# A change to a kernel

A Trainium2 kernel in Tile for eight cores. Each change is traced through the code before it is run; then its result is given, and at the end why.

## The inputs

From the reference program:

~~~python
D_MODEL = 1024
BATCH = 1
SEQ = 1024
DEPTH = 1
CHUNK = 64
HEAD_DIM = 64
N_HEADS_SB = 8
N_HEADS_FOX = 8
D_SB = N_HEADS_SB * HEAD_DIM
D_FOX = N_HEADS_FOX * HEAD_DIM
D_FF = 4 * D_MODEL
Q_BLOCK = 128
N_IN = 3 * D_SB + 3 * D_FOX + N_HEADS_FOX
N_MOD = 6
EPS = 1e-6
kernel_name = "hybrid_stickbreak_forgetting_adaln_block"
_drawn_inputs = setup_float32
def setup_float32(seed: int = 0) -> dict:
    key = jax.random.key(0)
    ks = jax.random.split(key, 20)
    f32 = jnp.float32
    nrm = lambda k, shape, s: (jax.random.normal(k, shape, f32) * s)
    D = D_MODEL
    return {
        "x": nrm(ks[0], (BATCH, SEQ, D), 1.0),
        "c": nrm(ks[1], (BATCH, D), 1.0),
        "w_ada": nrm(ks[2], (DEPTH, D, N_MOD * D), 0.2 * D ** -0.5),
        "b_ada": nrm(ks[3], (DEPTH, N_MOD * D), 0.02),
        "g_mix": 1.0 + nrm(ks[4], (DEPTH, D), 0.02),
        "w_in": nrm(ks[5], (DEPTH, D, N_IN), D ** -0.5),
        "b_f": 3.0 + nrm(ks[6], (DEPTH, N_HEADS_FOX), 0.5),
        "w_gate": nrm(ks[7], (DEPTH, D, 2 * D), D ** -0.5),
        "b_gate": nrm(ks[8], (DEPTH, 2 * D), 0.02),
        "w_out_sb": nrm(ks[9], (DEPTH, D_SB, D), D_SB ** -0.5),
        "w_out_fox": nrm(ks[10], (DEPTH, D_FOX, D), D_FOX ** -0.5),
        "w_o": nrm(ks[11], (DEPTH, D, D), D ** -0.5),
        "g_mlp": 1.0 + nrm(ks[12], (DEPTH, D), 0.02),
        "w_ff1": nrm(ks[13], (DEPTH, D, D_FF), D ** -0.5),
        "b_ff1": nrm(ks[14], (DEPTH, D_FF), 0.02),
        "w_ff2": nrm(ks[15], (DEPTH, D_FF, D), D_FF ** -0.5),
        "b_ff2": nrm(ks[16], (DEPTH, D), 0.02),
        "g_final": 1.0 + nrm(ks[17], (D,), 0.02),
    }
def setup_float32(seed=0):
    import zlib
    import numpy as np
    out = dict(_drawn_inputs(seed))
    spreads = {}
    factors = {'g_mix': 8.0,
     'b_f': 5.929,
     'b_gate': 21.994,
     'g_mlp': 8.0,
     'b_ff1': 8.0,
     'b_ff2': 200.0,
     'g_final': 24.266}
    for name, (base, spread) in spreads.items():
        noise = np.random.default_rng([zlib.crc32(name.encode()), seed]).standard_normal(out[name].shape)
        drawn = base * np.exp(spread * noise) if base else spread * noise
        out[name] = __import__('jax').numpy.asarray(drawn.astype(out[name].dtype))
    for name, factor in factors.items():
        out[name] = (out[name] * factor).astype(out[name].dtype)
    return out
def setup_inputs():
    return {k: jnp.asarray(v).astype(jnp.bfloat16) for k, v in setup_float32(0).items()}
~~~

## The kernel

This version passes the check below.

~~~python
import concourse.bass as bass
from concourse import mybir
from concourse.libnrt import PhysicalAddress, get_dma_mask_from_physical, logical_to_physical_core_id
ALL = ("core_a", "core_b", "hbm")
BF = mybir.dt.bfloat16
F32 = mybir.dt.float32
HF = mybir.dt.float16
ACT = mybir.ActivationFunctionType
OP = mybir.AluOpType
AX = mybir.AxisListType
NEG = -1.0e30
EPS = 1e-6
ASC = 64.0
def input_shard_spec():
    return {
        "x": (None, ALL, None),
        "c": (None, ALL),
        "w_ada": (None, ALL, None),
        "b_f": (None, ALL),
    }
def kernel(tc, ins, outs):
    from contextlib import ExitStack
    nc = tc.nc
    rg = [list(range(8))]
    pid = nc.sync.partition_id()
    V, S, G, T = nc.vector, nc.scalar, nc.gpsimd, nc.tensor
    nosync = mybir.DependencyInfo(mybir.DependencyClass.NoSync, mybir.DependencyReason.DATA)
    sync = mybir.DependencyInfo(mybir.DependencyClass.Sync, mybir.DependencyReason.DATA)
    def after(later, earlier):
        for a in later:
            for b in earlier:
                tc.add_manual_dep(a.ins, b.ins.name, nosync, reason="order")
    ctx = ExitStack()
    with ctx:
        cst = ctx.enter_context(tc.sbuf_pool(name="cst", bufs=1))
        wk = ctx.enter_context(tc.sbuf_pool(name="wk", bufs=3))
        wp = ctx.enter_context(tc.sbuf_pool(name="wp", bufs=19))
        ps = ctx.enter_context(tc.psum_pool(name="ps", bufs=8))
        def psb(dt=F32, name="pt"):
            return ps.tile([128, 512 if dt == F32 else 1024], dt, name=name, tag="ps")
        def gather(out, in_):
            with tc.collective(replica_groups=rg, shared_outs=[out], sems=1) as cc:
                inc = cc.remote_dma_broadcast_einops(out, in_, remote_sem=cc.sems[0], repeat="R p f -> S p R f")
                cc.wait_inc(cc.sems[0], inc, acquire=[out])
        xs = cst.tile([128, 1024], BF, name="xs")
        wada = cst.tile([128, 6144], BF, name="wada", tag="B12")
        cvec = cst.tile([128, 1], BF, name="cvec")
        vrA = cst.tile([56, 128], BF, name="vrA")
        vrB = cst.tile([42, 128], BF, name="vrB")
        def vrow(t, r, nm, n, eng):
            return eng.dma_start(out=t[r:r + n, :], in_=ins[nm][0].rearrange("(a p) -> a p", p=128))
        warm = cst.tile([128, 1], F32, name="warm")
        V.memset(warm[:], 0.0)
        S.activation(warm[:], warm[:], ACT.Sqrt)
        nc.sync.dma_start(out=xs[:], in_=ins["x"][0])
        nc.scalar.dma_start(out=wada[:, 1024:2048], in_=ins["w_ada"][0, :, 1024:2048])
        vrow(vrA, 8, "b_ada", 48, nc.scalar)
        vrow(vrA, 0, "g_mix", 8, nc.scalar)
        nc.scalar.dma_start(out=cvec[:], in_=ins["c"].rearrange("a p -> p a"))
        win = cst.tile([128, 8, 385], BF, name="win", tag="C6")
        wsrc = ins["w_in"][0].rearrange("(a p) n -> p a n", p=128)
        def win_load(slot, t):
            if slot == 6:
                return nc.sync.dma_start(out=win[:, :, 384:385], in_=wsrc[:, :, bass.ds(pid + 3072, 1)])
            return nc.sync.dma_start(out=win[:, :, slot * 64:slot * 64 + 64], in_=wsrc[:, :, bass.ds(pid * 64 + t * 512, 64)])
        for slot, t in ((0, 0), (1, 3), (2, 1), (3, 4)):
            win_load(slot, t)
        zer = cst.tile([128, 512], HF, name="zer")
        V.memset(zer[:], 0.0)
        def tri(name, dt, fill, pattern, cm, op, inv):
            t = cst.tile([128, 128], dt, name=name)
            V.memset(t[:], inv)
            G.affine_select(out=t[:], in_=t[:], pattern=[[pattern, 128]], compare_op=op, fill=fill, base=0, channel_multiplier=cm)
            return t
        ident = tri("ident", BF, 1.0, 1, -1, OP.not_equal, 0.0)
        identh = tri("identh", HF, 1.0, 1, -1, OP.not_equal, 0.0)
        triS = tri("triS", BF, 0.0, -1, 1, OP.is_gt, -1.0)
        triC = tri("triC", BF, 0.0, 1, -1, OP.is_ge, -1.0)
        cumF = tri("cumF", F32, 0.0, 1, -1, OP.is_ge, 1.0)
        mk_qk = tri("mk_qk", BF, NEG, -1, 1, OP.is_ge, 0.0)
        mk_kq = tri("mk_kq", BF, NEG, 1, -1, OP.is_ge, 0.0)
        bmask = cst.tile([24, 8], F32, name="bmask")
        V.memset(bmask[:], 1.0)
        G.affine_select(out=bmask[:], in_=bmask[:], pattern=[[-3, 8]], compare_op=OP.is_ge, fill=0.0, base=0, channel_multiplier=1)
        G.affine_select(out=bmask[:], in_=bmask[:], pattern=[[3, 8]], compare_op=OP.is_ge, fill=0.0, base=2, channel_multiplier=-1)
        def keep_warm(n, behind=None):
            p = psb()
            for _ in range(n):
                m = T.matmul(p[:], zer[:, 0:128], zer[:], start=True, stop=True)
                if behind:
                    after([m], [behind])
            return m
        kw = keep_warm(8)
        vp = psb(BF)
        vt = T.transpose(vp[:, 0:56], vrA[:], ident[0:56, 0:56])
        after([vt], [kw])
        vcA = cst.tile([128, 56], F32, name="vcA")
        V.tensor_scalar(vcA[:, 8:56], vp[:, 8:56], 0.125, None, OP.mult)
        V.tensor_scalar(vcA[:, 16:24], vcA[:, 16:24], 0.125, None, OP.add)
        V.tensor_copy(vcA[:, 0:8], vp[:, 0:8])
        V.tensor_scalar(vcA[:, 40:48], vcA[:, 40:48], 0.125, None, OP.add)
        gmixc = vcA[:, 0:8]
        badac = vcA[:, 8:56]
        parts = {}
        def ada_part(lo, hi, nm, behind=None):
            n = hi - lo
            p = psb()
            for t in range(lo, hi):
                m = T.matmul(p[:, t - lo:t - lo + 1], wada[:, t * 128:t * 128 + 128], cvec[:], start=True, stop=True)
                if behind:
                    after([m], [behind])
            part = cst.tile([128, n], F32, name="adp" + nm)
            parts[nm] = V.tensor_tensor(part[:], p[:, 0:n], badac[:, lo:hi], OP.add)
            return part
        def ada_sum(gat, n, nm):
            res = cst.tile([128, n], F32, name="adr" + nm)
            V.tensor_reduce(res[:], gat[:].rearrange("p r c -> p c r"), AX.X, OP.add)
            return res
        sq = wk.tile([128, 1024], F32, name="sq", tag="big", bufs=2)
        ssx = cst.tile([128, 2], F32, name="ssx")
        rx = cst.tile([128, 1], F32, name="rx")
        S.activation(sq[:, 0:512], xs[:, 0:512], ACT.Square, accum_out=ssx[:, 0:1])
        V.scalar_tensor_tensor(sq[:, 512:1024], xs[:, 512:1024], 1.0, xs[:, 512:1024], OP.mult, OP.mult, accum_out=ssx[:, 1:2])
        V.tensor_scalar(ssx[:, 1:2], ssx[:, 1:2], 1.0 / 1024, EPS, OP.mult, OP.add)
        rxs = S.activation(rx[:], ssx[:, 0:1], ACT.Sqrt, bias=ssx[:, 1:2], scale=1.0 / 1024)
        V.reciprocal(rx[:], rx[:])
        dgx = cst.tile([128, 128], HF, name="dgx")
        dgx_op = V.tensor_scalar(dgx[:], identh[:], rx[:], None, OP.mult)
        part_sc = ada_part(8, 16, "sc")
        hall = [cst.tile([128, 8, 4, 128], HF, name=f"hall{g}", tag=f"A8{g}") for g in range(2)]
        hown = [cst.tile([128, 2, 128], HF, name=f"hown{g}") for g in range(4)]
        hcp = []
        for g in range(4):
            hp = psb()
            for j in range(2):
                kk = g * 2 + j
                T.matmul(hp[:, j * 128:j * 128 + 128], xs[:, kk * 128:kk * 128 + 128], dgx[:], start=True, stop=True)
            hcp.append((S.copy if g % 2 else V.tensor_copy)(hown[g][:].rearrange("p a b -> p (a b)"), hp[:, 0:256]))
        softw = S.activation(warm[:], warm[:], ACT.Softplus)
        after([softw], hcp)
        tc.add_manual_dep(nc.sync.dma_start(out=wada[:, 0:1024], in_=ins["w_ada"][0, :, 0:1024]).ins, hcp[0].ins.name, sync, reason="gate")
        keep_warm(7)
        gsc = cst.tile([128, 8, 8], F32, name="gsc")
        gsh = cst.tile([128, 8, 8], F32, name="gsh")
        hq = [hall[g // 2][:, :, g % 2 * 2:g % 2 * 2 + 2, :] for g in range(4)]
        ctx1 = ExitStack()
        cc = ctx1.enter_context(tc.collective(replica_groups=rg, shared_outs=[gsc[:], hall[0][:], hall[1][:], gsh[:]], sems=6))
        isc = cc.remote_dma_broadcast_einops(gsc[:], part_sc[:], remote_sem=cc.sems[4], repeat="R p f -> S p R f")
        incs = [cc.remote_dma_broadcast_einops(hq[g], hown[g][:], remote_sem=cc.sems[g], repeat="R p k f -> S p R k f") for g in range(4)]
        cc.wait_inc(cc.sems[4], isc, acquire=[gsc[:]])
        A1 = cst.tile([128, 8], F32, name="A1")
        V.tensor_tensor(A1[:], ada_sum(gsc, 8, "sc")[:], gmixc, OP.mult)
        wqk = wp.tile([128, 8, 256], HF, name="wqk", tag="w")
        wv = cst.tile([128, 8, 129], HF, name="wv", tag="I4")
        for k in range(8):
            last_hv = V.tensor_scalar(wqk[:, k, :], win[:, k, 0:256], A1[:, k:k + 1], None, OP.mult)
        for a in ((4, 2), (5, 5), (6, 0)):
            tc.add_manual_dep(win_load(*a).ins, last_hv.ins.name, sync, reason="gate")
        cc.wait_inc(cc.sems[0], incs[0], acquire=[hq[0]])
        cc.wait_inc(cc.sems[1], incs[1], acquire=[hq[1]])
        def hx(k):
            return hall[k // 4][:, :, k % 4, :]
        pv = [psb() for _ in range(3)]
        pq = [psb() for _ in range(2)]
        pk = [psb() for _ in range(2)]
        def proj_qk(g, w):
            for h in range(2):
                for k in range(g * 2, g * 2 + 2):
                    m = T.matmul((pq, pk)[w][h][:], wqk[:, k, w * 128:w * 128 + 128], hx(k)[:, h * 4:h * 4 + 4, :], start=(k == 0), stop=(k == 7))
            return m
        for g in range(2):
            proj_qk(g, 0)
            mm1 = proj_qk(g, 1)
        cc.wait_inc(cc.sems[2], incs[2], acquire=[hq[2]])
        part_sh = ada_part(0, 8, "sh", mm1)
        proj_qk(2, 0)
        proj_qk(2, 1)
        ish = cc.remote_dma_broadcast_einops(gsh[:], part_sh[:], remote_sem=cc.sems[5], repeat="R p f -> S p R f")
        cc.wait_inc(cc.sems[3], incs[3], acquire=[hq[3]])
        cc.wait_inc(cc.sems[5], ish, acquire=[gsh[:]])
        ctx1.close()
        B1 = ada_sum(gsh, 8, "sh")
        B1h = cst.tile([128, 8], HF, name="B1h")
        V.tensor_copy(B1h[:], B1[:])
        gt1 = cst.tile([1, 1], HF, name="gt1")
        gate_h = parts["sh"]
        def gated(d, g):
            tc.add_manual_dep(d.ins, g.ins.name, sync, reason="gate")
            return d
        chain = []
        def load(dst, src, g=None, last=True):
            d = gated(nc.sync.dma_start(out=dst, in_=src), g or gate_h)
            if len(chain) >= 3:
                gated(d, chain[-3])
            if last:
                chain.append(d)
            return d
        def stream(shape, srcs, name, g=None):
            t = wp.tile(shape, BF, name=name, tag="w")
            pieces = srcs(t)
            for i, (dst, src) in enumerate(pieces):
                load(dst, src, g, i == len(pieces) - 1)
            return t
        def kcols(nm, k0, nk, c0, ncol, g=None):
            src = ins[nm][0].rearrange("(a p) n -> p a n", p=128)[:, k0:k0 + nk, c0:c0 + ncol]
            return stream([128, nk, ncol], lambda t: [(t[:], src)], f"{nm}_{k0}_{c0}", g)
        for r, nm, n in ((0, "g_mlp", 8), (8, "b_ff1", 32)):
            gated(vrow(vrB, r, nm, n, nc.sync), gate_h)
        gated(nc.sync.dma_start(out=vrB[40:42, :], in_=ins["b_gate"][0].rearrange("(a p) -> a p", p=128)[bass.ds(pid * 2, 2), :]), gate_h)
        bfb = cst.tile([128, 1], BF, name="bfb")
        load(bfb[:], ins["b_f"][0:1, :].to_broadcast([128, 1]))
        wg = wp.tile([128, 8, 256], BF, name="wg", tag="w")
        load(wg[:], ins["w_gate"][0].rearrange("(a p) n -> p a n", p=128)[:, :, bass.ds(pid * 256, 256)])
        load(wada[:, 2048:6144], ins["w_ada"][0, :, 2048:6144])
        wout = []
        for i in range(4):
            cs = slice(i * 256, i * 256 + 256)
            wout.append(stream([128, 8, 256], lambda t: [
                (t[0:64], ins["w_out_sb"][0].rearrange("(r d) n -> d r n", d=64)[:, :, cs]),
                (t[64:128], ins["w_out_fox"][0].rearrange("(r d) n -> d r n", d=64)[:, :, cs])], f"wout{i}"))
        wo = [kcols("w_o", 0, 8, i * 256, 256) for i in range(4)]
        b2b = cst.tile([128, 1024], BF, name="b2b")
        load(b2b[:], ins["b_ff2"][0:1, :].to_broadcast([128, 1024]))
        gfb = cst.tile([128, 1024], BF, name="gfb")
        load(gfb[:], ins["g_final"][:].unsqueeze(0).to_broadcast([128, 1024]))
        w1 = [kcols("w_ff1", 0, 8, i * 256, 256) for i in range(8)]
        ms = []
        ones = cst.tile([128, 128], BF, name="ones")
        ms.append(V.memset(ones[:], 1.0))
        onesh = cst.tile([128, 128], HF, name="onesh")
        ms.append(V.memset(onesh[:], 1.0))
        onesf = cst.tile([128, 128], F32, name="onesf")
        ms.append(V.memset(onesf[:], 1.0))
        qs = cst.tile([128, 1024], HF, name="qs", tag="E2")
        KS = cst.tile([128, 1024], HF, name="KS", tag="H2")
        qf = cst.tile([128, 1024], HF, name="qf", tag="F2")
        kf = cst.tile([128, 1024], HF, name="kf", tag="G2")
        ms.append(V.memset(qf[96:128, :], 0.0))
        ms.append(V.memset(qf[64:96, :], ASC))
        ms.append(V.memset(kf[64:96, :], 0.0))
        ms.append(V.memset(kf[96:128, :], ASC))
        vf = cst.tile([128, 8, 65], HF, name="vf")
        ms.append(V.memset(vf[:], 1.0))
        zero8 = cst.tile([128, 8], F32, name="zero8")
        ms.append(V.memset(zero8[:], 0.0))
        after(ms, [last_hv])
        vs = cst.tile([128, 8, 64], HF, name="vs")
        fraw = cst.tile([128, 8], F32, name="fraw")
        bff = cst.tile([128, 1], F32, name="bff")
        ge = cst.tile([128, 8], F32, name="ge")
        ph_sig, ph_sp, ph_exp = [], [], []
        wvo = V.tensor_tensor(wv[:, 0:4, :], win[:, 0:4, 256:385], A1[:, 0:4].unsqueeze(2).to_broadcast([128, 4, 129]), OP.mult)
        after([wvo], [parts["sh"]])
        for k in range(4, 8):
            S.activation(wv[:, k, :], win[:, k, 256:385], ACT.Copy, scale=A1[:, k:k + 1])
        proj_qk(3, 0)
        hs = [slice(h * 512, h * 512 + 512) for h in range(2)]
        proj_qk(3, 1)
        pbq = psb()
        for w in range(2):
            for k in range(8):
                T.matmul(pbq[:, w:w + 1], win[:, k, w * 128:w * 128 + 128], B1h[:, k:k + 1], start=(w == 0 and k == 0), stop=(k == 7), skip_group_check=True)
        bqk = cst.tile([128, 2], F32, name="bqk")
        V.tensor_scalar(bqk[:, 0:1], pbq[:, 0:1], 0.125, None, OP.mult)
        V.tensor_copy(bqk[:, 1:2], pbq[:, 1:2])
        bq, bk = bqk[:, 0:1], bqk[:, 1:2]
        for h in range(2):
            V.tensor_scalar(qs[:, hs[h]], pq[h][:], 0.125, bq, OP.mult, OP.add)
        for h in range(2):
            S.activation(KS[:, hs[h]], pk[h][:], ACT.Identity, bias=bk)
        for src, dst in ((qs, qf), (KS, kf)):
            V.tensor_copy(dst[0:64, :], src[64:128, :])
            V.tensor_copy(src[64:128, :], src[0:64, :])
        pbv = psb()
        for k in range(8):
            T.matmul(pbv[:, 0:129], B1h[:, k:k + 1].to_broadcast([128, 128]), win[:, k, 256:385], start=(k == 0), stop=(k == 7))
        bv = cst.tile([128, 129], F32, name="bv")
        V.tensor_copy(bv[:], pbv[:, 0:129])
        off, tot = [], 0
        for i in range(8):
            off.append(tot)
            tot += (8 - i) * 128
        beta = cst.tile([128, tot], HF, name="beta", tag="BT")
        Lt = cst.tile([128, tot], BF, name="Lt", tag="LT")
        def sb_prep(dst, func, ph):
            for pair in (((1, 0), (0, 0)), ((1, 1), (1, 2)), ((1, 3), (1, 4)), ((0, 1), (1, 5)), ((0, 2), (1, 6)), ((0, 3), (1, 7))):
                todo = []
                lone = ph is ph_sp and pair[0] in ((1, 0), (1, 1))
                for half, (h, i) in enumerate(pair):
                    q0 = max(i, 4 * h) * 128
                    q1 = (4 * h + 4) * 128
                    n = q1 - q0
                    z = psb()
                    r = slice(0, 64) if lone else slice(half * 64, half * 64 + 64)
                    T.matmul(z[:, 0:n], KS[r, i * 128:i * 128 + 128], qs[r, q0:q1], start=True, stop=True)
                    todo.append((z, n, off[i] + q0 - i * 128, i >= 4 * h))
                for z, n, o, diag in todo:
                    ph.append(S.activation(dst[:, o:o + n], z[:, 0:n], func))
                    if diag:
                        G.affine_select(out=dst[:, o:o + 128], in_=dst[:, o:o + 128], pattern=[[1, 128]], compare_op=OP.is_gt, fill=0.0, base=0, channel_multiplier=-1)
                yield
        pvv = [pv[b][:, 0:(3, 3, 2)[b] * 129].rearrange("p (j d) -> p j d", d=129) for b in range(3)]
        pvs = [slice(b * 3, min(b * 3 + 3, 8)) for b in range(3)]
        V.tensor_tensor(bff[:], bfb[:], bv[:, 128:129], OP.add)
        def v_out(b):
            n = (3, 3, 2)[b]
            for d, c in ((vs[:, pvs[b], :], 0), (vf[:, pvs[b], 0:64], 64)):
                V.tensor_tensor(d, pvv[b][:, :, c:c + 64], bv[:, c:c + 64].unsqueeze(1).to_broadcast([128, n, 64]), OP.add)
        def proj_v():
            for i in range(8):
                for k in range(8):
                    T.matmul(pv[i // 3][:, (i % 3) * 129:(i % 3) * 129 + 129], hx(k)[:, i, :], wv[:, k, :],
                             start=(k == 0 and i % 3 == 0), stop=(k == 7), skip_group_check=True)
                if i in (2, 5, 7):
                    b = i // 3
                    V.tensor_scalar(fraw[:, pvs[b]], pvv[b][:, :, 128], bff[:], -1.0, OP.add, OP.mult)
                    if i < 7:
                        v_out(b)
                yield
        pvg = proj_v()
        for _ in range(3):
            next(pvg)
        spg = sb_prep(Lt, ACT.Softplus, ph_sp)
        wgS = wp.tile([128, 8, 256], HF, name="wgS", tag="w")
        wgo = []
        next(spg)
        for r in range(4):
            next(spg)
            next(pvg)
            for k in range(r * 2, r * 2 + 2):
                wgo.append(V.tensor_scalar(wgS[:, k, :], wg[:, k, :], A1[:, k:k + 1], None, OP.mult))
        next(pvg)
        next(pvg, None)
        vpb = psb(BF)
        T.transpose(vpb[:, 0:42], vrB[:], ident[0:42, 0:42])
        vcB = cst.tile([128, 42], F32, name="vcB")
        after([V.tensor_copy(vcB[:], vpb[:, 0:42])], wgo)
        gmlpc, b1c, bgc = vcB[:, 0:8], vcB[:, 8:40], vcB[:, 40:42]
        hb = cst.tile([128, 2], F32, name="hb")
        pbg = psb()
        for j in range(2):
            for k in range(8):
                T.matmul(pbg[:, j:j + 1], wg[:, k, j * 128:j * 128 + 128], B1h[:, k:k + 1], start=(j == 0 and k == 0), stop=(k == 7), skip_group_check=True)
        V.tensor_tensor(hb[:], bgc, pbg[:, 0:2], OP.add)
        V.tensor_scalar(hb[:], hb[:], 0.5, None, OP.mult)
        ph_sp.append(S.activation(ge[:], fraw[:], ACT.Softplus))
        next(spg)
        next(spg, None)
        gi = cst.tile([128, 8], F32, name="gi")
        V.tensor_tensor_scan(gi[:], ge[:], zero8[:], 0.0, OP.add, OP.add)
        V.tensor_tensor(gi[:], gi[:], ge[:], OP.subtract)
        v_out(2)
        tg = cst.tile([128, 2, 8, 128], HF, name="tg")
        tgs = cst.tile([128, 2, 8, 128], HF, name="tgs")
        def gates():
            for j in range(2):
                for h in range(2):
                    p = psb()
                    for k in range(8):
                        T.matmul(p[:], wgS[:, k, j * 128:j * 128 + 128], hx(k)[:, h * 4:h * 4 + 4, :], start=(k == 0), stop=(k == 7))
                        if k % 2 and k < 7:
                            yield
                    yield
                    ph_exp.append(S.activation(tgs[:, j, h * 4:h * 4 + 4, :], p[:].rearrange("p (r s) -> p r s", s=128), ACT.Tanh, scale=0.5, bias=hb[:, j:j + 1]))
        btg = sb_prep(beta, ACT.Sigmoid, ph_sig)
        gg = gates()
        next(btg)
        next(btg)
        next(gg)
        p = psb()
        T.matmul(p[:, 0:8], cumF[:], ge[:], start=True, stop=False)
        T.matmul(p[:, 0:8], onesf[:], gi[:], start=False, stop=True)
        def split3(src, n, nm):
            sp = cst.tile([128, n, 3], HF, name=nm)
            ra = cst.tile([128, n], F32, name=nm + "a")
            rb = cst.tile([128, n], F32, name=nm + "b")
            V.tensor_copy(sp[:, :, 0], src)
            V.tensor_tensor(ra[:], src, sp[:, :, 0], OP.subtract)
            V.tensor_copy(sp[:, :, 1], ra[:])
            V.tensor_tensor(rb[:], ra[:], sp[:, :, 1], OP.subtract)
            V.tensor_copy(sp[:, :, 2], rb[:])
            return sp
        def split_rows(dst, sp, mask):
            n = sp.shape[1]
            p = psb()
            T.matmul(p[0:n, 0:128], sp, identh[:], start=True, stop=True)
            V.tensor_tensor(dst.rearrange("p (j s) -> p j s", s=128), p[0:n, 0:128].unsqueeze(1).to_broadcast([n, 8, 128]),
                            mask.unsqueeze(2).to_broadcast([n, 8, 128]), OP.mult)
        nF = cst.tile([128, 8], F32, name="nF")
        V.tensor_scalar(nF[:], p[:, 0:8], 1.0 / ASC, None, OP.mult)
        fsp = split3(nF[:], 8, "fsp")
        ocat = cst.tile([128, 8, 128], HF, name="ocat", tag="I2")
        nm = cst.tile([128, 8], F32, name="nm")
        nmh = cst.tile([128, 8], HF, name="nmh")
        nm2 = cst.tile([128, 8, 2], F32, name="nm2")
        V.memset(nm2[:, 0:4, 1], NEG)
        def fox_max():
            for jb in range(7, -1, -1):
                c, j = jb // 4, jb % 4
                for h in range(c + 1):
                    n = 512 if h < c else (j + 1) * 128
                    p = psb()
                    T.matmul(p[:, 0:n], qf[:, jb * 128:jb * 128 + 128], kf[:, h * 512:h * 512 + n], start=True, stop=(h < c))
                    if h == c:
                        T.matmul(p[:, j * 128:j * 128 + 128], ident[:], mk_qk[:], start=False, stop=True)
                    V.tensor_reduce(nm2[:, jb, h:h + 1], p[:, 0:n], AX.X, OP.max)
                    yield
        def fox_m():
            V.tensor_tensor(nm[:], nm2[:, :, 0], nm2[:, :, 1], OP.max)
            V.tensor_scalar(nmh[:], nm[:], -1.0 / ASC, None, OP.mult)
        def fox_s(c, i):
            q0 = max(i, 4 * c) * 128
            q1 = (4 * c + 4) * 128
            n = q1 - q0
            diag = i >= 4 * c
            p = psb()
            T.matmul(p[:, 0:n], kf[:, i * 128:i * 128 + 128], qf[:, q0:q1], start=True, stop=not diag)
            if diag:
                T.matmul(p[:, 0:128], ident[:], mk_kq[:], start=False, stop=True)
            w = wk.tile([128, 512], HF, name="pf", tag="pf", bufs=4)
            ph_exp.append(S.activation(w[:, 0:n], p[:, 0:n], ACT.Exp))
            return w
        def fox_av(c, i, O, w):
            q0 = max(i, 4 * c) * 128
            n = (4 * c + 4) * 128 - q0
            for j in range(n // 128):
                jb = q0 // 128 + j
                T.matmul(O[:, (jb - 4 * c) * 65:(jb - 4 * c) * 65 + 65], w[:, j * 128:j * 128 + 128], vf[:, i, :],
                         start=(i == 4 * c + 3), stop=(i == 0), skip_group_check=True)
        def fox_done(c, O):
            rs = cst.tile([128, 4], F32, name=f"rs{c}")
            Ov = O[:, 0:260].rearrange("p (j d) -> p j d", d=65)
            V.reciprocal(rs[:], Ov[:, :, 64])
            V.tensor_tensor(ocat[:, 4 * c:4 * c + 4, 64:128], Ov[:, :, 0:64], rs[:].unsqueeze(2).to_broadcast([128, 4, 64]), OP.mult)
        def sb_geo(c, i):
            q0 = max(i, 2 * c) * 128
            n = (2 * c + 2) * 128 - q0
            return q0 // 128, n, 256 - n, off[i] + q0 - i * 128
        def sb_p(c, i, P):
            jb, n, a, o = sb_geo(c, i)
            if i < 2 * c + 1:
                _, n1, a1, o1 = sb_geo(c, i + 1)
                T.matmul(P[:, a1:256], triC[:], Lt[:, o1:o1 + n1], start=False, stop=False, skip_group_check=True)
            T.matmul(P[:, a:256], triS[:], Lt[:, o:o + n], start=(i == 2 * c + 1), stop=False, skip_group_check=True)
            w = wk.tile([128, 256], HF, name="ws", tag="ws", bufs=8)
            ph_exp.append(S.activation(w[:, 0:n], P[:, a:256], ACT.Exp))
            V.tensor_tensor(w[:, 0:n], w[:, 0:n], beta[:, o:o + n], OP.mult)
            return w
        def sb_av(c, i, O, w):
            jb, n, a, o = sb_geo(c, i)
            for j in range(n // 128):
                T.matmul(O[:, (jb + j) * 64:(jb + j) * 64 + 64], w[:, j * 128:j * 128 + 128], vs[:, i, :],
                         start=False, stop=False, skip_group_check=True)
        def run(*gens):
            gens = list(gens)
            while gens:
                for g in list(gens):
                    if next(g, gens) is gens:
                        gens.remove(g)
        from itertools import chain as seq
        next(gg)
        next(btg)
        next(gg)
        split_rows(kf[64:88, :], fsp[:].rearrange("p j c -> p (j c)"), bmask[:])
        next(btg)
        mx = fox_max()
        for st in (mx, mx, gg, btg, mx, mx, gg, btg, mx, mx, mx, mx):
            next(st)
        Os = psb()
        T.matmul(Os[:], identh[:], zer[:], start=True, stop=False, skip_group_check=True)
        P = [psb() for _ in range(4)]
        Of = {}
        fx = [(0, i) for i in range(3, -1, -1)] + [(1, i) for i in range(7, -1, -1)]
        todo = [[(c, i) for i in range(2 * c + 1, -1, -1)] for c in range(4)]
        gatb = cst.tile([128, 8, 32], F32, name="gatb")
        orecv = cst.tile([128, 8, 128], HF, name="orecv")
        ctx2 = ExitStack()
        osend = cst.tile([128, 8, 128], HF, name="osend", tag="D2")
        def to_send(b, n):
            otp = psb(HF)
            for j in range(n):
                T.transpose(otp[:, j * 128:j * 128 + 128], ocat[:, b + j, :], identh[:])
            return V.tensor_copy(osend[:, b:b + n, :].rearrange("p a b -> p (a b)"), otp[:, 0:n * 128])
        def sb_done(b, n, eng):
            return eng(ocat[:, b:b + n, 0:64], Os[:, b * 64:(b + n) * 64].rearrange("p (j d) -> p j d", d=64))
        pend = []
        for rnd in range(9):
            new = []
            for c in (3, 2, 1, 0):
                if todo[c]:
                    i = todo[c].pop(0)[1]
                    new.append((sb_av, (c, i, Os, sb_p(c, i, P[c]))))
            if rnd < 2:
                next(mx)
                next(mx)
            if rnd == 1:
                next(mx, None)
                fox_m()
            if rnd == 2:
                split_rows(qf[96:104, :], nmh[:], ident[0:8, 0:8])
            for _ in range((0, 0, 2, 2, 3, 3, 2, 0, 0)[rnd]):
                c, i = fx.pop(0)
                if c not in Of:
                    Of[c] = psb()
                new.append((fox_av, (c, i, Of[c], fox_s(c, i))))
            for _ in range((2, 2, 1, 1, 1, 1, 1, 1, 0)[rnd]):
                next(gg, None)
            if rnd == 3:
                cc = ctx2.enter_context(tc.collective(replica_groups=rg, shared_outs=[gatb[:], tg[:, 0], orecv[:], tg[:, 1]], sems=4))
                partb = ada_part(16, 48, "b")
                inc = cc.remote_dma_broadcast_einops(gatb[:], partb[:], remote_sem=cc.sems[0], repeat="R p f -> S p R f")
                cc.wait_inc(cc.sems[0], inc, acquire=[gatb[:]])
            if rnd == 4:
                inc = cc.remote_dma_broadcast_einops(tg[:, 0], tgs[:, 0], remote_sem=cc.sems[1], rearrange="R p S f -> S p R f")
                cc.wait_inc(cc.sems[1], inc, acquire=[tg[:, 0]])
            for f, a in pend:
                f(*a)
                if f is fox_av and a[1] == 0:
                    fox_done(a[0], a[2])
            pend = new
            if rnd == 5:
                sb_done(0, 4, V.tensor_copy)
            if rnd == 6:
                sb_done(4, 2, V.tensor_copy)
            if rnd == 7:
                to_send(0, 4)
                to_send(4, 2)
        ph_exp.append(sb_done(6, 2, S.copy))
        sent = to_send(6, 2)
        mod2 = cst.tile([128, 32], F32, name="mod2")
        after([V.tensor_reduce(mod2[:], gatb[:].rearrange("p r c -> p c r"), AX.X, OP.add)], [sent])
        B2, GT2 = mod2[:, 8:16], mod2[:, 24:32]
        GT1 = cst.tile([128, 8], F32, name="GT1")
        V.tensor_scalar(GT1[:], mod2[:, 0:8], 0.5, None, OP.mult)
        A2 = cst.tile([128, 8], F32, name="A2")
        V.tensor_tensor(A2[:], mod2[:, 16:24], gmlpc, OP.mult)
        after(ph_sig, ph_sp)
        after(ph_exp, ph_sig)
        inc = cc.remote_dma_broadcast_einops(orecv[:], osend[:], remote_sem=cc.sems[2], rearrange="R p S f -> S p R f")
        cc.wait_inc(cc.sems[2], inc, acquire=[orecv[:]])
        for _ in gg:
            pass
        inc = cc.remote_dma_broadcast_einops(tg[:, 1], tgs[:, 1], remote_sem=cc.sems[3], rearrange="R p S f -> S p R f")
        cc.wait_inc(cc.sems[3], inc, acquire=[tg[:, 1]])
        ctx2.close()
        go = V.tensor_copy(gt1[:], orecv[0:1, 0, 0:1])
        w1 += [kcols("w_ff1", 0, 8, i * 256, 256, go) for i in range(8, 16)]
        w2 = [[kcols("w_ff2", f * 4, 4, h * 512, 512, go) for f in range(8)] for h in range(2)]
        sqw = S.activation(warm[:], warm[:], ACT.Sqrt)
        after([sqw], ph_exp)
        xTp = psb(BF)
        for k in range(8):
            T.transpose(xTp[:, k * 128:k * 128 + 128], xs[:, k * 128:k * 128 + 128], ident[:])
        GA = cst.tile([128, 8], F32, name="GA")
        V.tensor_tensor(GA[:], GT1[:], A2[:], OP.mult)
        xT = cst.tile([128, 8, 128], BF, name="xT")
        V.tensor_copy(xT[:].rearrange("p a b -> p (a b)"), xTp[:])
        xTA = cst.tile([128, 8, 128], HF, name="xTA")
        for n in range(8):
            V.tensor_scalar(xTA[:, n, :], xT[:, n, :], A2[:, n:n + 1], None, OP.mult)
        keep_warm(1)
        mT = cst.tile([128, 8, 128], HF, name="mT", tag="F2")
        x2T = cst.tile([128, 8, 128], HF, name="x2T", tag="C6")
        sqT = cst.tile([128, 8, 128], BF, name="sqT", tag="H2")
        x2A = cst.tile([128, 8, 129], HF, name="x2A", tag="G2")
        pw = [psb(), psb()]
        def wo_mm(k, n):
            T.matmul(pw[n // 4][:, (n % 4) * 128:(n % 4) * 128 + 128], wo[n // 2][:, k, (n % 2) * 128:(n % 2) * 128 + 128], mT[:, k, :],
                     start=(k == 0 and n % 4 == 0), stop=(k == 7), skip_group_check=True)
        for g in range(4):
            pa, pb = psb(), psb()
            for j in range(2):
                js = slice(j * 128, j * 128 + 128)
                for r in range(8):
                    T.matmul(pa[:, js], wout[g][0:64, r, js], orecv[0:64, r, :], start=(r == 0), stop=(r == 7))
                    T.matmul(pb[:, js], wout[g][64:128, r, js], orecv[64:128, r, :], start=(r == 0), stop=(r == 7))
            m1 = wk.tile([128, 256], F32, name="m1", tag="m1", bufs=2)
            m2 = wk.tile([128, 256], F32, name="m2", tag="m2", bufs=2)
            gs = slice(g * 2, g * 2 + 2)
            V.scalar_tensor_tensor(m1[:].rearrange("p (a b) -> p a b", a=2), tg[:, :, g, :], 1.0, pa[:, 0:256].rearrange("p (a b) -> p a b", a=2), OP.add, OP.mult)
            V.scalar_tensor_tensor(m2[:].rearrange("p (a b) -> p a b", a=2), tg[:, :, 4 + g, :], 1.0, pb[:, 0:256].rearrange("p (a b) -> p a b", a=2), OP.add, OP.mult)
            V.tensor_tensor(mT[:, gs, :].rearrange("p a b -> p (a b)"), m1[:], m2[:], OP.add)
        for k in range(6):
            for n in range(8):
                wo_mm(k, n)
        for n in range(8):
            wo_mm(6, n)
            wo_mm(7, n)
        for n in range(8):
            V.scalar_tensor_tensor(x2A[:, n, 0:128], pw[n // 4][:, (n % 4) * 128:(n % 4) * 128 + 128], GA[:, n:n + 1], xTA[:, n, :], OP.mult, OP.add)
        V.tensor_copy(x2A[:, :, 128], B2)
        for n in range(8):
            V.scalar_tensor_tensor(x2T[:, n, :], pw[n // 4][:, (n % 4) * 128:(n % 4) * 128 + 128], GT1[:, n:n + 1], xT[:, n, :], OP.mult, OP.add)
            if n % 4 == 3:
                S.activation(sqT[:, n - 3:n + 1, :], x2T[:, n - 3:n + 1, :], ACT.Square)
        r2 = cst.tile([128, 128], F32, name="r2")
        def rms2():
            sp2 = psb()
            for k in range(8):
                T.matmul(sp2[:, 0:128], ones[:], sqT[:, k, :], start=(k == 0), stop=(k == 7))
            epst = cst.tile([128, 1], F32, name="epst")
            G.memset(epst[:], EPS)
            S.activation(r2[:], sp2[:, 0:128], ACT.Sqrt, bias=epst[:], scale=1.0 / 1024)
            V.reciprocal(r2[:], r2[:])
        uT = cst.tile([128, 32, 128], BF, name="uT", tag="B12")
        t2 = cst.tile([128, 1024], F32, name="t2", tag="LT")
        def ff1(p, j, f, k, start):
            T.matmul(p[:, j * 129:j * 129 + 129], w1[f // 2][:, k, (f % 2) * 128:(f % 2) * 128 + 128], x2A[:, k, :], start=start, stop=(k == 7), skip_group_check=True)
        p01 = [psb(), psb()]
        for k in range(8):
            for f in range(6):
                ff1(p01[f // 3], f % 3, f, k, k == 0 and f % 3 == 0)
        rms2()
        for g in range(11):
            fs = list(range(g * 3, min(g * 3 + 3, 32)))
            nf = len(fs)
            if g < 2:
                p = p01[g]
            else:
                p = psb()
                for j, f in enumerate(fs):
                    for k in range(8):
                        ff1(p, j, f, k, k == 0 and j == 0)
            pv3 = p[:, 0:nf * 129].rearrange("p (j d) -> p j d", d=129)
            cb = wk.tile([128, 3], F32, name="cb", tag="cb")
            V.tensor_tensor(cb[:, 0:nf], pv3[:, :, 128], b1c[:, fs[0]:fs[0] + nf], OP.add)
            ur = wk.tile([128, 3, 128], F32, name="ur", tag="ur", bufs=2)
            V.tensor_tensor(ur[:, 0:nf, :], pv3[:, :, 0:128], r2[:].unsqueeze(1).to_broadcast([128, nf, 128]), OP.mult)
            uh = wk.tile([128, 3, 128], HF, name="uh", tag="uh", bufs=2)
            for j in range(nf):
                S.activation(uh[:, j, :], ur[:, j, :], ACT.Relu, bias=cb[:, j:j + 1])
            V.tensor_tensor(uT[:, fs[0]:fs[0] + nf, :], uh[:, 0:nf, :], uh[:, 0:nf, :], OP.mult)
            if g in (5, 7):
                h = (g - 5) // 2
                sl = slice(h * 512, h * 512 + 512)
                p = psb(HF)
                for k in range(4):
                    T.transpose(p[:, k * 128:k * 128 + 128], x2T[:, h * 4 + k, :], identh[:])
                V.tensor_tensor(t2[:, sl], t2[:, sl], p[:, 0:512], OP.add)
            if g == 3:
                gt2b = cst.tile([128, 1024], F32, name="gt2b")
                for h in range(2):
                    dg = wk.tile([128, 4, 128], HF, name="dg", tag="big", bufs=2)
                    for k in range(4):
                        dgo = G.tensor_scalar(dg[:, k, :], identh[:], GT2[:, h * 4 + k:h * 4 + k + 1], None, OP.mult)
                        after([dgo], [go])
                    p = psb()
                    T.matmul(p[:], onesh[:], dg[:].rearrange("p a b -> p (a b)"), start=True, stop=True)
                    V.tensor_copy(gt2b[:, h * 512:h * 512 + 512], p[:])
                t2op = G.tensor_tensor(t2[:], gt2b[:], b2b[:], OP.mult)
                after([t2op], [go])
        fall = [cst.tile([128, 8, 512], BF, name=f"fall{h}", tag=f"A8{h}") for h in range(2)]
        for h in range(2):
            after([G.memset(fall[h][:], 0.0)], [t2op])
        x3 = cst.tile([128, 1024], F32, name="x3", tag="BT")
        ss3 = cst.tile([128, 3], F32, name="ss3")
        xg = cst.tile([128, 1024], F32, name="xg", tag="I4")
        srt = cst.tile([128, 1], F32, name="srt")
        for i, (c0, c1) in enumerate(((0, 512), (512, 896), (896, 1024))):
            y = psb()
            n, h = c1 - c0, c0 // 512
            for f in range(32):
                T.matmul(y[:, 0:n], uT[:, f, :], w2[h][f // 4][:, f % 4, c0 - 512 * h:c1 - 512 * h], start=(f == 0), stop=(f == 31))
            sl = slice(c0, c1)
            V.tensor_tensor(x3[:, sl], y[:, 0:n], gt2b[:, sl], OP.mult)
            V.tensor_tensor(x3[:, sl], x3[:, sl], t2[:, sl], OP.add)
            sq3 = wk.tile([128, 512], F32, name="sq3", tag="big", bufs=2)
            S.activation(sq3[:, 0:n], x3[:, sl], ACT.Square, accum_out=ss3[:, i:i + 1])
            (G if i < 2 else V).tensor_tensor(xg[:, sl], x3[:, sl], gfb[:, sl], OP.mult)
            if i == 1:
                V.tensor_tensor(srt[:], ss3[:, 0:1], ss3[:, 1:2], OP.add)
                V.tensor_scalar(srt[:], srt[:], 1.0 / 1024, EPS, OP.mult, OP.add)
        r3 = cst.tile([128, 1], F32, name="r3")
        S.activation(r3[:], ss3[:, 2:3], ACT.Sqrt, bias=srt[:], scale=1.0 / 1024)
        V.reciprocal(r3[:], r3[:])
        fin = [cst.tile([128, 512], BF, name=f"fin{h}") for h in range(2)]
        fp = [fin[q // 2][:, q % 2 * 256:q % 2 * 256 + 256] for q in range(4)]
        for q in range(4):
            sl = slice(q * 256, q * 256 + 256)
            if q % 2:
                S.activation(fp[q], xg[:, sl], ACT.Copy, scale=r3[:])
            else:
                V.tensor_scalar(fp[q], xg[:, sl], r3[:], None, OP.mult)
        phys_of = [[logical_to_physical_core_id(lg, node, trn_type="TRN2") for lg in range(128)] for node in range(4)]
        narms = 128 if phys_of[0] == phys_of[1] else 512
        fq = [fall[q // 2][:, :, q % 2 * 256:q % 2 * 256 + 256] for q in range(4)]
        ranks = ((1, 4), (4, 8))
        parts8 = [fq[q][:, a:b, :] for q in range(4) for a, b in ranks]
        with tc.collective(replica_groups=rg, shared_outs=parts8, sems=8) as cc:
            for arm in tc.SwitchCoreId([mybir.EngineType.Pool], n=narms):
                phys = phys_of[arm.node_id_4]
                rank = arm.logical % 8
                first = arm.logical - rank
                root = phys[first]
                if rank:
                    pa = PhysicalAddress.from_phys(root, node_id=arm.node_id_4)
                    mask = get_dma_mask_from_physical(phys[arm.logical], root)
                    for q in range(4):
                        cc.remote_dma(fq[q][:, rank, :], fp[q], remote_sem=cc.sems[2 * q + rank // 4], pid=pa.pnc, routing_id=pa.rid, dma_engine_mask=mask)
                else:
                    cc.wait_entry_barrier(synchronizes=parts8)
                    def inc(r0, r1):
                        return sum(bin(get_dma_mask_from_physical(phys[first + r], root)).count("1") for r in range(r0, r1))
                    for n in range(8):
                        cc.wait_inc(cc.sems[n], inc(*ranks[n % 2]), acquire=[parts8[n]])
        ov = outs[0][0].rearrange("(r p) f -> p r f", p=128)
        for h in range(2):
            nc.scalar.dma_start(out=ov[:, 0, h * 512:h * 512 + 512], in_=fin[h][:])
        for n in range(8):
            a, b = ranks[n % 2]
            nc.sync.dma_start(out=ov[:, a:b, n // 2 * 256:n // 2 * 256 + 256], in_=parts8[n])
~~~

## The check

Each version is built for the chip and then run in the instruction-level simulator with its race detector on. The run must end, and the outputs must be finite and agree with the reference within bounds. A version can fail by a data race, a semaphore race, a deadlock, NaN or inf, wrong values, a read of memory that it has not written, or a refusal by the build. The simulator fills memory that was never written with NaN and refuses most reads of bytes that still belong to an earlier tile. Tile gives a tile its slot at its first write; tiles of one tag take their slots in the order in which the code first writes them, while other ready work may be reordered; a deadlock over slots is found when the kernel is built.

## Change 1, to the kernel above

~~~diff
--- before.py
+++ after.py
@@ -343,6 +343,7 @@
                 T.matmul(pbg[:, j:j + 1], wg[:, k, j * 128:j * 128 + 128], B1h[:, k:k + 1], start=(j == 0 and k == 0), stop=(k == 7), skip_group_check=True)
         V.tensor_tensor(hb[:], bgc, pbg[:, 0:2], OP.add)
         V.tensor_scalar(hb[:], hb[:], 0.5, None, OP.mult)
+        w1 += [kcols("w_ff1", 0, 8, i * 256, 256) for i in range(8, 10)]
         ph_sp.append(S.activation(ge[:], fraw[:], ACT.Softplus))
         next(spg)
         next(spg, None)
@@ -544,7 +545,7 @@
         cc.wait_inc(cc.sems[3], inc, acquire=[tg[:, 1]])
         ctx2.close()
         go = V.tensor_copy(gt1[:], orecv[0:1, 0, 0:1])
-        w1 += [kcols("w_ff1", 0, 8, i * 256, 256, go) for i in range(8, 16)]
+        w1 += [kcols("w_ff1", 0, 8, i * 256, 256, go) for i in range(10, 16)]
         w2 = [[kcols("w_ff2", f * 4, 4, h * 512, 512, go) for f in range(8)] for h in range(2)]
         sqw = S.activation(warm[:], warm[:], ACT.Sqrt)
         after([sqw], ph_exp)
~~~

### Trace

1. The diff, in order.
   - Hunk 1, after the `hb` scaling, adds `w1 += [kcols("w_ff1", 0, 8, i * 256, 256) for i in range(8, 10)]`. It touches two tiles of pool `wp`, tag "w" (bufs=19), two DMAs on `nc.sync`, and the list `chain`; the gate defaults to `gate_h`.
   - Hunk 2 changes the later loop from `range(8, 16)` to `range(10, 16)`, gated by `go`. It touches the same tag and list.

2. Indices. After the early line `w1` has 8 entries. Hunk 1 appends columns 2048:2304 and 2304:2560 as entries 8 and 9. Hunk 2 appends i = 10 to 15, the last being 3840:4096. `ff1` reads `w1[f // 2]`: f=0 reads entry 0, f=16 entry 8, f=19 entry 9, f=31 entry 15. Each entry holds its own column block. `kcols` passes a lambda that `stream` calls at once, so no late binding of `i` arises. Tile names w_ff1_0_2048 and w_ff1_0_2304 each occur once.

3. Slots of tag "w" in order of first write: `wqk` 1, `wg` 2, `wout` 3 to 6, `wo` 7 to 10, `w1[0..7]` 11 to 18, `wgS` 19. All 19 slots are then taken. The next tiles are `w1[8]` and `w1[9]`. Before the change they were also the 20th and 21st, because no tag "w" tile lies between the new place and the old. The sequence of the tag is unchanged, and so is the pool size: every tile is 8*256*2 = 4096 bytes per partition, `w2` included at 4*512*2.

4. Can the 20th and 21st tiles obtain slots without waiting on something that waits on them? `wqk` is read only by `proj_qk`, whose last trips are `proj_qk(3, 0)` and `proj_qk(3, 1)`, well above the new line. `wg` is read by the eight `wgS` scalings and by the 16 `pbg` matmuls; the last of those, j=1, k=7, stands just above. Those matmuls need `B1h`, from `gsh`, whose wait is in the closed `ctx1`. So two slots become free through instructions earlier in the code, none of which reads `w1[8]` or `w1[9]`. The cycle does not form.

5. Could the sync queue stall something needed? The new DMAs wait for `gate_h`, for `chain[-3]`, and for a slot. For `w1[8]`, `chain[-3]` is the load of `w1[5]`; for `w1[9]`, `w1[6]`; then `w1[10]` looks back to `w1[7]`, and `w1[15]` to `w1[12]`. Each look-back is an earlier load on the same queue. The loads that `pbg`, `wgS`, `vrB` and `bfb` use are all queued earlier. The next sync loads in code are those gated by `go`. A stall therefore delays only later work.

6. Losing the `go` gate: did it order any data? `go` copies one element of `orecv` to `gt1`, labelled only "gate"; the slots of `w1[8]` and `w1[9]` never hold `orecv`. The overwrite of the old `wqk` or `wg` bytes is ordered by tile tracking of their readers, which generates the semaphores. `w1[10..15]` and `w2` keep `go`. The new DMAs may be in flight during the second collective, but its shared outputs `gatb`, `tg` and `orecv` are in pool `cst`, at disjoint addresses.

7. Reads of the new tiles: `ff1` at g=5 takes f=15 to 17, so `w1[8]` is first read long after its load, with a tracked dependency on the DMA. The Trainium skill's DMA page says all data has landed only at the full semaphore increment; the generated waits use that. The load is a plain bf16 copy from HBM to 128 partitions on sync, with no cast, which HWDGE allows.

8. Neighbours: the line stands between a Vector op and a Scalar `Softplus`, and adds no instruction to either queue. PSUM tiles are untouched, and the `after` lists receive nothing new.

9. Weighing: no fault was found. The riskiest new access is the DMA of `w1[9]` into a slot freed by `wqk` or `wg` while early Tensor work may still run; it is closed by the tracked release after the `pbg` line that reads `wg[:, k, j * 128:j * 128 + 128]`. The forecast is that the version builds and gives unchanged values, with two loads moved earlier.

Verdict before the run: it passes the check (chance of passing: 94 in 100).

### Result

The version passed the check.

## Why change 1 passed

A near version deadlocked:

~~~text
concourse.bass_interp.DeadlockException: Deadlock detected!
Tile wgS_463 (needed by I-489, InstTensorScalarPtr from kernel.py::332) is waiting for a slot of tag 'w' of pool 'wp' (bufs=19); all of that tag's slots are held by w_ff1_0_0_343, w_ff1_0_1024_351, w_ff1_0_1280_353, w_ff1_0_1536_355, w_ff1_0_1792_357, w_ff1_0_2048_464, w_ff1_0_2304_466, w_ff1_0_256_345, w_ff1_0_512_347, w_ff1_0_768_349, w_o_0_0_331, w_o_0_256_333, w_o_0_512_335, w_o_0_768_337, wg_316, wout0_319, wout1_322, wout2_325, wout3_328.
If the tiles on a line above must be live at the same time, raise bufs= for their tag or give some of them another tag.
[cut]
~~~

From that version to this one:

~~~diff
--- before.py
+++ after.py
@@ -323,5 +323,4 @@
         spg = sb_prep(Lt, ACT.Softplus, ph_sp)
         wgS = wp.tile([128, 8, 256], HF, name="wgS", tag="w")
-        w1 += [kcols("w_ff1", 0, 8, i * 256, 256) for i in range(8, 10)]
         wgo = []
         next(spg)
@@ -345,4 +344,5 @@
         V.tensor_tensor(hb[:], bgc, pbg[:, 0:2], OP.add)
         V.tensor_scalar(hb[:], hb[:], 0.5, None, OP.mult)
+        w1 += [kcols("w_ff1", 0, 8, i * 256, 256) for i in range(8, 10)]
         ph_sp.append(S.activation(ge[:], fraw[:], ACT.Softplus))
         next(spg)
~~~

Tile gives slots of one tag in the order of first writes in the code, as the check's rules state, and the message shows that order at work. Tag "w" has `bufs=19`. First writes before the new line are `wqk`, `wg`, four `wout`, four `wo`, eight `w1` and, through `wgo.append(V.tensor_scalar(wgS[:, k, :], ...))`, `wgS`: 19 tiles. The new `kcols` loads come after that loop and after the `pbg` matmuls, so they need two slots, and the two that come free are `wqk` (last read in `proj_qk(3, 1)`) and `wg` (last read by the `pbg` matmuls). Neither release depends on a new tile.

The easy break is the place of the line. In the near version it stood just after `wgS = wp.tile(...)`, which takes no slot, and before the first write of `wgS`. The two loads then came 19th and 20th: one took the last free slot, the other that of `wqk`. The message lists `w_ff1_0_2048_464` and `w_ff1_0_2304_466` among the holders, together with `wg_316`, and not `wqk`. `wgS` waits for a slot; `wg` cannot be released before `wgS` is computed from it; the weights held are read only later. In the passing order `wgS` is served first.

The trace in hindsight. Steps 3 and 4 decided it: `wgS` is 19th, and the two loads reuse the slots of `wqk` and `wg`, whose last readers stand above the line. Recounted: 1+1+4+4+8+1 = 19; 4096 bytes for each tile.

The look-back pairs in step 5 hold, since each `kcols` call appends one entry to `chain`. Step 6's claim that the slots never hold `orecv` holds, as that tile is in `cst`. The result settles the doubts over the slot cycle and over dropping the `go` gate, for the simulator only; no run on a chip is shown.

To carry over. When loads into a full Tile tag are moved earlier, count first writes, not `tile()` calls, up to the new place, and check that the loads, and every tile of that tag first written after them, can obtain a slot without waiting on something that waits on them.
